# A change to a kernel

A Trainium2 kernel in Tile. Each change is traced through the code before it is run; then its result is given, and at the end why.

## The inputs

From the reference program:

~~~python
D_MODEL = 1024
BATCH = 1
SEQ = 512
DEPTH = 2
N_MIXERS = 2
CONV_CHANNELS = D_MODEL
CONV_WIDTH = 31
HEAD_DIM = 64
HEADS_PER_GROUP = 4
DILATION_PAIRS = ((128, 1), (512, 4), (2048, 16))
N_GROUPS = len(DILATION_PAIRS)
N_HEADS = N_GROUPS * HEADS_PER_GROUP
D_ATTN = N_HEADS * HEAD_DIM
N_BUCKETS = 32
REL_MAX_DISTANCE = 2048
D_FF = -(-8 * D_MODEL // (3 * 256)) * 256
EPS = 1e-6
N_CONV_LAYERS = (DEPTH + 1) // 2
N_ATTN_LAYERS = DEPTH // 2
NEG_INF = -1e30
DEPTH_2 = 1
RET_HEADS = 8
DSA_HEADS = 8
RET_WIDTH = RET_HEADS * HEAD_DIM
DSA_WIDTH = DSA_HEADS * HEAD_DIM
MIX_WIDTH = RET_WIDTH + DSA_WIDTH
IDX_HEADS = 8
IDX_DIM = 64
TOPK_MAX = 256
RET_CHUNK = 128
Q_BLOCK = 128
D_FF_2 = 2816
CONV_WIDTH_2 = 3
ROPE_THETA = 10000.0
IN_SIZES = (RET_WIDTH, RET_WIDTH, RET_WIDTH, RET_WIDTH,
            DSA_WIDTH, HEAD_DIM, HEAD_DIM,
            IDX_HEADS * IDX_DIM, IDX_DIM, IDX_HEADS)
_drawn_inputs = setup_inputs
def setup_inputs(seed=0):
    out = dict(first_inputs(seed))
    for name, value in second_inputs(seed + 1).items():
        if name != "x":
            out[name + "_2"] = value
    return out
def setup_inputs(seed=0):
    import zlib
    import numpy as np
    out = dict(_drawn_inputs(seed))
    spreads = {}
    factors = {'conv_b_pw1': 2.685,
     'conv_ln_b': 3.103,
     'mix_norm_post_2': 3.507,
     'ffn_norm_pre_2': 3.483,
     'ffn_norm_post_2': 5.084,
     'conv_b_2': 7.058}
    for name, (base, spread) in spreads.items():
        noise = np.random.default_rng([zlib.crc32(name.encode()), seed]).standard_normal(out[name].shape)
        drawn = base * np.exp(spread * noise) if base else spread * noise
        out[name] = __import__('jax').numpy.asarray(drawn.astype(out[name].dtype))
    for name, factor in factors.items():
        out[name] = (out[name] * factor).astype(out[name].dtype)
    return out
~~~

## The kernel

This version passes the check below. Parts that the changes do not touch are left out, as marked.

~~~python
import math
import numpy as np
import concourse.bass as bass
import concourse.tile as tile
from concourse import mybir
F32 = mybir.dt.float32
F32R = mybir.dt.float32r
AF = mybir.ActivationFunctionType
ALU = mybir.AluOpType
AX = mybir.AxisListType
PSUM = bass.MemoryType.PSUM
P = 128
T = 512
D = 1024
KD = D // P
FF = 2816
MF = FF // P
HALF = MF // 2
EPS = 1e-6
NEG = -1e30
CW = 31
HD = 64
DIL = ((128, 1), (512, 4), (2048, 16))
NRET = 8
FULL = slice(0, T)
HALVES = (slice(0, T // 2), slice(T // 2, T))
ACC = ALU.add
MUL = ALU.mult
SUB = ALU.subtract
UW = CW - 1 + T + 1
PE_GROUPS = [8, 0, 0, 4, 5, 8, 8, 8]
VEC = {}
def _layout():
    o = 0
    for n, w in (("nm0", 8), ("nf0", 8), ("nm1", 8), ("nf1", 8), ("fin", 8), ("bpw1", 16), ("wdw", 8 * CW), ("wdq", 8 * 32), ("bdw", 8),
                 ("lng", 8), ("lnb", 8), ("bpw2", 8), ("pre2", 8), ("post2", 8), ("fpre2", 8), ("fpost2", 8),
                 ("cw", 3 * 2 * MF), ("cb", 2 * MF)):
        VEC[n] = (o, w)
        o += w
    return o
NV = _layout()
def t5_bucket(dist):
    n = np.maximum(dist, 0)
    nf = np.maximum(n, 1).astype(np.float32)
    large = 16 + (np.log(nf / np.float32(16)) / np.float32(math.log(2048 / 16)) * np.float32(16)).astype(np.int32)
    return np.where(n < 16, n, np.minimum(large, 31))
def const_arrays():
    c = {}
    c["ident"] = np.eye(P, dtype=np.float32)
    c["quad"] = np.ascontiguousarray(np.tile(np.eye(32, dtype=np.float32), (4, 1)))
    oh = np.zeros((32, 3, 384), np.float32)
    inv = np.full((4, 3, 384), 8 * NEG, np.float32)
    e = np.arange(383)
    dist = 255 - e
    for g, (w, d) in enumerate(DIL):
# ... lines 56 to 64 left out
def block2_consts():
    c = {}
    inv = 10000.0 ** (-np.arange(0, HD, 2, dtype=np.float32) / HD)
    ang = np.arange(T, dtype=np.float32)[:, None] * inv[None, :].astype(np.float32)
    cos, sin = np.cos(ang).T.astype(np.float32), np.sin(ang).T.astype(np.float32)
    c["ropeC"] = np.ascontiguousarray(np.tile(cos, (4, 1)))
    c["ropeS"] = np.ascontiguousarray(np.concatenate([-sin, sin, -sin, sin], 0))
    lg = np.log(1.0 - 2.0 ** (-5.0 - np.arange(NRET, dtype=np.float64)))
    pos = np.arange(P)
    diff = pos[None, :] - pos[:, None]
    dec = np.where(diff >= 0, np.exp(lg[:, None, None] * np.maximum(diff, 0)), 0.0) * HD ** -0.5
    order = [0, 2, 4, 6, 1, 3, 5, 7]
    c["decT"] = np.ascontiguousarray(dec[order].transpose(1, 0, 2)).astype(np.float32)
    head = np.arange(P) // HD
    c["bdiag"] = (head[:, None] == head[None, :]).astype(np.float32)
    xi = np.exp(lg[:, None] * (pos + 1.0)[None, :])
    c["xi"] = np.stack([xi[2 * k + head] for k in range(4)], 1).astype(np.float32)
    c["zeta"] = np.ascontiguousarray((np.exp(lg[:, None] * (P - 1.0 - pos)[None, :]) * HD ** -0.5).T).astype(np.float32)
    gc = np.exp(lg * P)
    c["gamC"] = np.stack([gc[2 * k + head] for k in range(4)], 1).astype(np.float32)
    i = np.arange(P)
    c["causal"] = np.where(i[None, :] <= i[:, None], 0.0, 8 * NEG).astype(np.float32)
    return c
def _units_m(w, pad=None):
    k, n = w.shape
    return np.ascontiguousarray(w.reshape(k // P, P, n // P, P).transpose(2, 1, 0, 3)).reshape(n // P, P, k)
def _units_pair(a, b):
    ua, ub = _units_m(a), _units_m(b)
    return np.ascontiguousarray(np.stack([ua, ub], 1)).reshape(-1, P, a.shape[0])
def _units_down(w):
    k, n = w.shape
    blk = w.reshape(2, HALF, P, 2, 512).transpose(0, 3, 1, 2, 4).reshape(2, 2 * HALF // 2, 2, P, 512)
    return np.ascontiguousarray(blk.transpose(0, 1, 3, 2, 4)).reshape(2, HALF, P, 1024)
def _cols(v):
    return np.ascontiguousarray(v.reshape(-1, P).T)
def prep(inp):
    f = lambda n: np.asarray(inp[n])
    a = {}
    a["xT"] = np.ascontiguousarray(f("x")[0].T).reshape(KD, P, T)
    w = f("conv_w_pw1")[0]
    a["w_pw1"] = _units_pair(w[:, :D], w[:, D:])
# ... lines 106 to 113 left out
    v = vc.reshape(2, 4, P, 3, 256).transpose(3, 0, 2, 1, 4)
    a["w_v"] = np.ascontiguousarray(v).reshape(6, P, 1024)
    a["w_o"] = _units_m(f("attn_w_o")[0])
    a["rel"] = np.ascontiguousarray(f("rel_bias"))
    w = f("w_in_2")[0]
    rq, rk, rv, rg, aq, ak, av, iq, ik, iw = np.split(w, np.cumsum([512, 512, 512, 512, 512, 64, 64, 512, 64])[:9], 1)
    qk = [m for c in range(4) for m in (rq[:, c * P:(c + 1) * P], rk[:, c * P:(c + 1) * P])]
    a["w_f2"] = _units_m(np.concatenate([ik, ak, iq] + qk + [aq, rg], 1))
# ... lines 122 to 128 left out
    def put(n, x):
        o, wd = VEC[n]
        vec[:, o:o + wd] = x
# ... lines 132 to 154 left out
class Kern:
    def __init__(self, tc, A, O, stop=None):
        self.tc, self.nc, self.A, self.O, self.stop = tc, tc.nc, A, O, stop
        self.NR, self.NH = 3, 5
    def weight_order(self):
        A = self.A
        u = []
        def all_of(n, lo=0, hi=None):
            for i in range(lo, A[n].shape[0] if hi is None else hi):
                u.append(A[n][i])
        all_of("w_pw1")
        all_of("w_pw2")
        def ffn(l):
            for h in range(2):
                all_of(f"w_gu{l}", h * 2 * HALF, (h + 1) * 2 * HALF)
                for i in range(HALF):
                    u.append(A[f"w_dn{l}"][h, i])
# ... lines 172 to 189 left out
    def start_stream(self):
        self.units = self.weight_order()
        self.upos = 0
        self.ready = []
    def _prep_unit(self):
        if self.upos >= len(self.units):
            return
        src = self.units[self.upos]
        self.upos += 1
        n = src.shape[-1]
        nc = self.nc
        raw = self.wp.tile([P, 1024], F32, tag="raw", name="raw", bufs=self.NR)
        nc.sync.dma_start(raw[:, :n], src)
        h = self.wp.tile([P, 1024], F32R, tag="wh", name="wh", bufs=self.NH)
        nc.scalar.activation(h[:, :n], raw[:, :n], AF.Copy)
        lo = self.wp.tile([P, 1024], F32R, tag="wl", name="wl", bufs=self.NH)
        nc.vector.tensor_tensor(lo[:, :n], raw[:, :n], h.bitcast(F32)[:, :n], op=SUB)
        self.ready.append((h, lo))
    def unit(self):
        self._prep_unit()
        return self.ready.pop(0)
    def v(self, name, i):
        o = VEC[name][0] + i
        return self.vec[:, o:o + 1]
    def tmp(self, name="t", dt=F32, bufs=None, cols=T):
        return self.tp.tile([P, cols], dt, tag=name, name=name, **({} if bufs is None else {"bufs": bufs}))
    def psb(self, shape=None, name="mm"):
        return self.pp.tile(shape or [P, T], F32, tag="mm", name=name, bufs=6)
    def aux(self, shape=None, name="aux"):
        return self.pp.tile(shape or [P, T], F32, tag="aux", name=name, bufs=2)
    def mm3(self, ps, lh, ll, rh, rl, start, stop):
        nc = self.nc
        nc.tensor.matmul(ps, lh, rh, start=start, stop=False, skip_group_check=True)
        nc.tensor.matmul(ps, lh, rl, start=False, stop=False, skip_group_check=True)
        nc.tensor.matmul(ps, ll, rh, start=False, stop=stop, skip_group_check=True)
    def split(self, src, h, l):
        self.nc.scalar.activation(h, src, AF.Copy)
        self.nc.vector.tensor_tensor(l, src, h.bitcast(F32), op=SUB)
    def prod_m(self, nm, rh, rl, evac, first=1, K=KD, fh=False, lh=0):
        i = 0
        while i < nm:
            if i == 0:
                g, halves = first, fh
            elif lh and i == nm - lh:
                g, halves = lh, True
            else:
                g, halves = 1, False
            ws = [[] for _ in range(g)]
            for sl in (HALVES if halves else (FULL,)):
                if halves:
                    banks = [self.psb() for _ in range((g + 1) // 2)]
                    ps = [banks[j // 2][:, HALVES[j % 2]] for j in range(g)]
                else:
                    ps = [self.psb() for _ in range(g)]
                for k in range(K):
                    for j in range(g):
                        if k % 8 == 0 and len(ws[j]) == k // 8:
                            ws[j].append(self.unit())
                        wh, wl = ws[j][k // 8]
                        s = slice((k % 8) * P, (k % 8 + 1) * P)
                        self.mm3(ps[j], wh[:, s], wl[:, s], rh[k][:, sl], rl[k][:, sl],
                                 k == 0 and (j % 2 == 0 or not halves), k == K - 1)
                for j in range(g):
                    evac(i + j, ps[j], sl)
            i += g
    def sq_start(self):
        self.sqacc = [None, None]
        self.sqlast = [None, None]
    def sq_add(self, src, which=0, sl=FULL, last=False):
        nc = self.nc
        n = sl.stop - sl.start
# ... lines 261 to 280 left out
    def colsum(self, ps, which=0, sl=FULL, col=0, fresh=True):
        nc = self.nc
        acc, last = self.sqacc[which][0], self.sqlast[which]
        nb = (sl.stop - sl.start) // P
        for b in range(nb):
            t = sl.start + b * P
            nc.tensor.matmul(ps[:, col + b:col + b + 1], acc[:, t:t + P], self.ones[:, 0:1], start=fresh and b == 0,
                             stop=last is None, skip_group_check=True)
        if last is not None:
            for b in range(nb):
                nc.tensor.matmul(ps[:, col + b:col + b + 1], last[:, b * P:(b + 1) * P], self.ones[:, 0:1], start=False,
                                 stop=True, skip_group_check=True)
    def rstd_of(self, ps, n=4, dim=D):
        nc = self.nc
        m = self.sp.tile([P, n], F32, tag="ms", name="ms", bufs=2)
        nc.vector.tensor_scalar(m, ps, 1.0 / dim, EPS, op0=MUL, op1=ACC)
        r = self.sp.tile([P, n], F32, tag="rs", name="rs", bufs=4)
        nc.gpsimd.tensor_tensor(r, m, self.mhalf[:, 0:1].to_broadcast([P, n]), op=ALU.pow)
        return r
    def tok_bcast(self, r, out=None, copy=True):
        nc = self.nc
        n = r.shape[-1]
        ps = self.aux()
        for b in range(n):
            nc.tensor.matmul(ps[:, b * P:(b + 1) * P], r[:, b:b + 1].to_broadcast([P, P]), self.ident, start=True,
                             stop=True)
        if not copy:
            return ps[:, :n * P]
        if out is None:
            out = self.tmp("rstdB", bufs=1)
        nc.scalar.activation(out[:, :n * P], ps[:, :n * P], AF.Copy)
        return out
    def rms_finish(self, sl=FULL, copy=True):
        ps = self.aux()
        nb = (sl.stop - sl.start) // P
        self.colsum(ps, sl=sl)
        r = self.rstd_of(ps[:, 0:nb], nb)
        return r, self.tok_bcast(r, copy=copy)
    def alloc_hl(self, h, l, c):
        if c % 4 == 0:
            self.h4 = self.ap.tile([P, 4, T], F32R, tag="xh", name="h4")
            self.l4 = self.ap.tile([P, 4, T], F32R, tag="xl", name="l4")
        h[c], l[c] = self.h4[:, c % 4], self.l4[:, c % 4]
    def feed(self, c, gname, sl=FULL, x=None, sq=True, last=False):
        nc = self.nc
        x = self.x[c] if x is None else x
        g = self.v(gname, c)
        if sl.start == 0:
            self.alloc_hl(self.xh, self.xl, c)
        h, l = self.xh[c], self.xl[c]
        nc.scalar.activation(h[:, sl], x[:, sl], AF.Copy, scale=g)
        nc.vector.scalar_tensor_tensor(l[:, sl], x[:, sl], g, h.bitcast(F32)[:, sl], op0=MUL, op1=SUB)
        if sq:
            self.sq_add(x[:, sl], sl=sl, last=last)
    def ffn_tail(self, gate, up, mids):
        nc = self.nc
        mid = self.tmp("t")
        nc.vector.tensor_tensor(mid, gate, up, op=MUL)
        h = self.mp.tile([P, T], F32R, tag="mh", name="mh")
        l = self.mp.tile([P, T], F32R, tag="ml", name="ml")
        self.split(mid, h, l)
        mids.append((h, l))
# ... lines 343 to 362 left out
    def ffn1_chunk(self, i, ps, sl):
        nc = self.nc
        t = self.tmp("t")
        nc.vector.tensor_tensor(t, ps, self.rB, op=MUL)
        if i % 2 == 0:
            s = self.tmp("sg", bufs=2)
            nc.scalar.activation(s, t, AF.Silu)
            self.gate = s
        else:
            self.ffn_tail(self.gate, t, self.mids)
    def ffn_last(self, after):
        def f(c, ps, half):
            self.nc.vector.tensor_tensor(self.x[c], ps, self.x[c], op=ACC)
            if half == 1:
                after(c)
        return f
    def conv_layer(self):
        nc = self.nc
        tc = self.tc
        with tc.tile_pool(name="conv", bufs=1) as cp:
            a_t, us, self.U, self.W = {}, {}, {}, {}
            def pw1(i, ps, sl):
# ... lines 385 to 394 left out
                u = cp.tile([P, UW], F32, tag="u", name="u", bufs=6)
# ... lines 396 to 409 left out
            muB, rB = cp.tile([P, T], F32, name="muB"), cp.tile([P, T], F32, name="rB2")
# ... lines 411 to 415 left out
            def pw2(c, ps, sl):
                nc.vector.scalar_tensor_tensor(self.x[c][:, sl], ps, self.v("bpw2", c), self.x[c][:, sl], op0=ACC, op1=ACC)
                self.feed(c, "nf0", sl)
# ... lines 419 to 421 left out
    def shifts(self, c, u, cp):
        nc = self.nc
        scr = self.dp.tile([P, UW], F32, name=f"uscr{c}")
        nc.sync.dma_start(scr, u)
        U = cp.tile([P, 4, UW - 3], F32, tag="U", name="U", bufs=3)
# ... lines 427 to 429 left out
        W = cp.tile([P, 32, 32], F32, tag="W", name="W", bufs=2)
# ... lines 431 to 434 left out
    def wtap(self, c, j):
        o = VEC["wdw"][0] + c * CW + j
        return self.vec[:, o:o + 1]
    def dw(self, c, u, cp, vs, sl=FULL, ps=None, last=False):
# ... lines 439 to 441 left out
        if sl.start == 0:
            vs[c] = cp.tile([P, T], F32, tag=f"v{c}", name=f"v{c}")
        vt = vs[c][:, sl]
        if ng:
            if ps is None:
                ps = self.psb()
            U, W = self.U[c], self.W[c]
# ... lines 449 to 462 left out
        if c == 0:
# ... lines 464 to 466 left out
            self.sh = cp.tile([P, T], F32, tag="shift", name="shift")
# ... lines 468 to 472 left out
        if c == 0:
            self.qacc = cp.tile([P, T], F32, tag="qacc", name="qacc")
            nc.scalar.activation(self.qacc, vt, AF.Square)
            self.vacc = cp.tile([P, T], F32, tag="vacc", name="vacc")
# ... lines 477 to 485 left out
    def ln(self, vs, cp, sl, muB, rB):
# ... lines 487 to 494 left out
        st = self.sp.tile([P, 8], F32, tag="lnst", name="lnst", bufs=2)
        nc.vector.tensor_scalar(st[:, 0:nb], ps[:, 0:nb], 1.0 / D, None, op0=MUL)
        m2 = self.sp.tile([P, 4], F32, tag="lnm2", name="lnm2", bufs=2)
        nc.vector.tensor_tensor(m2[:, :nb], st[:, 0:nb], st[:, 0:nb], op=MUL)
        var = self.sp.tile([P, 4], F32, tag="lnvar", name="lnvar", bufs=2)
        nc.vector.scalar_tensor_tensor(var[:, :nb], ps[:, 4:4 + nb], 1.0 / D, m2[:, :nb], op0=MUL, op1=SUB)
        nc.vector.tensor_scalar(var[:, :nb], var[:, :nb], EPS, None, op0=ACC)
        r = self.sp.tile([P, 4], F32, tag="rs", name="rs", bufs=4)
        nc.gpsimd.tensor_tensor(r[:, :nb], var[:, :nb], self.mhalf[:, 0:1].to_broadcast([P, nb]), op=ALU.pow)
        if t0 == 0:
            warm = self.sp.tile([P, 1], F32, name="warm")
# ... lines 506 to 517 left out
    def attn_bias(self, bp):
        nc, A = self.nc, self.A
        rel = bp.tile([32, 12], F32, name="rel")
        nc.scalar.dma_start(rel, A["rel"])
        oh = bp.tile([32, 3, 384], F32, name="onehot")
        nc.scalar.dma_start(oh, A["onehot"])
        inv = bp.tile([4, 3, 384], F32, name="inval")
        nc.scalar.dma_start(inv, A["inval"])
        fr = self.dp.tile([12, 384], F32, name="fr")
        for g in range(3):
            ps = self.aux([P, T])
            nc.tensor.matmul(ps[0:4, 0:384], rel[:, g * 4:(g + 1) * 4], oh[:, g], start=True, stop=True)
            f = bp.tile([4, 384], F32, tag="frow", name="frow", bufs=2)
            nc.vector.scalar_tensor_tensor(f, ps[0:4, 0:384], 8.0, inv[:, g], op0=MUL, op1=ACC)
            nc.scalar.dma_start(fr[g * 4:(g + 1) * 4, :], f)
        self.fr = self.dp.tile([12, P, 384], F32, name="frr")
        nc.gpsimd.dma_start(self.fr, fr[:, None, :].to_broadcast([12, P, 384]))
    def bias_tiles(self, bp):
        nc = self.nc
        self.bias = []
        for g in range(3):
            lo = 0 if g == 0 else 128
            n = 256 - lo
            bt = bp.tile([P, 4, n], F32, name=f"bias{g}")
            row = self.fr[g * 4, 0]
            src = bass.AP(row.tensor, row.offset + P - 1 + lo, [[383, P], [384 * P, 4], [1, n]])
            nc.gpsimd.dma_start(bt, src)
            self.bias.append(bt)
    def tok_view(self, ap, g):
        return ap.rearrange("(b p) c -> p b c", p=P) if g == 0 else ap.rearrange("(p b) c -> p b c", b=4)
    def perm(self, ap):
        return ap.rearrange("p (i r) -> p r i", r=4)
# ... lines 550 to 584 left out
        per = 256 if g == 0 else 128
# ... lines 586 to 606 left out
    def v_steps(self, g):
        nc = self.nc
        w = [self.unit() for _ in range(2)]
        vt = self.vt[g] = self.bp.tile([P, 4, 256], F32, tag="vt", name="vt", bufs=3)
        def stat(t, b):
            return t[:, b * P:(b + 1) * P] if g == 0 else self.perm(t)[:, b, :]
# ... lines 613 to 625 left out
    def combine(self):
        nc, sp = self.nc, self.sp
        sc = self.dp.tile([T, 24], F32, name="stats")
# ... lines 629 to 631 left out
        cb = sp.tile([P, 2, 4, 24], F32, name="cb")
# ... lines 633 to 635 left out
        m = sp.tile([P, 8, 4], F32, name="cm")
        nc.vector.tensor_tensor(m, c[:, :, 0, 0], c[:, :, 1, 0], op=ALU.min)
        nc.vector.tensor_tensor(m, m, c[:, :, 2, 0], op=ALU.min)
        e = sp.tile([P, 3, 8, 4], F32, name="ce")
# ... lines 640 to 642 left out
        d = sp.tile([P, 3, 8, 4], F32, name="cd")
# ... lines 644 to 647 left out
        rc = sp.tile([P, 8, 4], F32, name="crc")
        nc.vector.reciprocal(rc, d[:, 0])
        for g in range(3):
            o = 4 * min(g, 1)
            w = sp.tile([P, 4, 4], F32, name=f"cw{g}")
# ... lines 653 to 679 left out
        po = self.psb()
# ... lines 681 to 696 left out
    def aslot(self, name, dt=F32):
        return self.bp.tile([P, T], dt, tag="slot", name=name, bufs=27)
    def attention_layer(self):
        nc, tc = self.nc, self.tc
        self.qs, self.ks, self.prob, self.vt, self.oh, self.ol = {}, {}, {}, {}, {}, {}
        with tc.tile_pool(name="attn", bufs=1) as bp:
            self.bp = bp
            self.r0, self.rB = self.rms_finish()
            rscr = self.dp.tile([T, 1], F32, name="rscr")
            nc.sync.dma_start(rscr.rearrange("(b p) c -> p b c", p=P), self.r0[:, :, None])
            t = self.sp.tile([P, 4, 1], F32, name="rperm")
# ... lines 708 to 710 left out
            self.st = self.sp.tile([P, 3, 4, 2, 4], F32, name="st")
            def evac(i, ps, sl):
                g, kind, pair = i // 4, (i // 2) % 2, i % 2
                self.qk_evac(g, kind, pair, ps)
            def scores(g):
                for h in range(4):
                    self.scores(g, h)
# ... lines 718 to 740 left out
            def last(c, ps, sl):
                nc.vector.tensor_tensor(self.x[c], ps, self.x[c], op=ACC)
                self.feed(c, "nf1")
            oh, ol = dict(self.oh), dict(self.ol)
            self.prod_m(8, oh, ol, last, first=4, K=6)
    def between(self, c):
        nc = self.nc
        self.sq_add(self.x[c])
        nc.scalar.activation(self.x[c], self.x[c], AF.Copy, scale=self.v("fin", c))
        self.feed(c, "pre2", sq=False)
        self.sq_add(self.x[c], 1)
        self.spill(c, self.x[c])
    def spill(self, c, x):
        if c == 0:
            self.xs = {}
        self.xs[c] = self.dp.tile([P, T], F32, name=f"xs{c}")
        self.nc.gpsimd.dma_start(self.xs[c], x)
    def b2_norm(self):
        nc = self.nc
        ps = self.aux()
        self.colsum(ps)
        self.colsum(ps, 1, col=4, fresh=False)
        r1 = self.rstd_of(ps[:, 0:4])
        m = self.bp.tile([P, 4], F32, name="b2m")
# ... lines 765 to 767 left out
        self.r12 = self.bp.tile([P, 4], F32, name="r12")
        nc.vector.tensor_tensor(self.r12, r1, r2, op=MUL)
        self.rB = self.tok_bcast(self.r12)
        self.r1B = self.bp.tile([P, T], F32, name="r1B")
        self.tok_bcast(r1, self.r1B)
    def slot(self, name="sl", dt=F32):
        return self.bp.tile([P, T], dt, tag="slot", name=name, bufs=31)
    def rope(self, ps, out=None):
        nc = self.nc
        raw, sw = self.tmp("t"), self.bp.tile([P, T], F32, tag="rp", name="sw", bufs=4)
        nc.scalar.activation(raw, ps, AF.Copy)
        for q in range(4):
            o = 32 * (q ^ 1)
            nc.scalar.dma_start(sw[32 * q:32 * q + 32, :], raw[o:o + 32, :])
        nc.vector.tensor_tensor(raw, raw, self.cr, op=MUL)
        nc.gpsimd.tensor_tensor(sw, sw, self.sr, op=MUL)
        out = raw if out is None else out
        nc.vector.tensor_tensor(out, raw, sw, op=ACC)
        return out
    def stack_q(self, nat):
        nc = self.nc
        q0, q1, lo = self.slot("qs", F32R), self.slot("qs", F32R), self.slot("lo")
        a, b = slice(0, 64), slice(64, 128)
        nc.scalar.activation(q0, nat, AF.Copy)
        nc.scalar.activation(q1[a], nat[b], AF.Copy)
        nc.vector.tensor_tensor(lo, nat, q0.bitcast(F32), op=SUB)
        nc.scalar.activation(q0[b], lo[a], AF.Copy)
        nc.scalar.activation(q1[b], lo[b], AF.Copy)
        return [q0, q1]
    def ik_evac(self, ps):
        nc = self.nc
        nat = self.rope(ps)
        self.kk = []
        for hh in range(2):
            a, b = (slice(0, 64), slice(64, 128)) if hh == 0 else (slice(64, 128), slice(0, 64))
            kh, kl = self.slot("kh", F32R), self.slot("kl", F32R)
            nc.scalar.activation(kh[a], nat[a], AF.Copy)
            nc.scalar.activation(kh[b], nat[a], AF.Copy)
            nc.vector.tensor_tensor(kl[a], nat[a], kh[a].bitcast(F32), op=SUB)
            nc.scalar.activation(kl[b], kl[a].bitcast(F32), AF.Copy)
            self.kk.append((kh, kl))
    def q_evac(self, out):
        def f(i, ps, sl):
            out.extend(self.stack_q(self.rope(ps)))
        return f
    def rqk_evac(self, i, ps, sl):
        t = self.slot("rqk")
        self.rope(ps, t)
        (self.rk if i % 2 else self.rq).append(t)
    def rg_evac(self, c, ps):
        t = self.tmp("t")
        self.nc.vector.tensor_tensor(t, ps, self.rB, op=MUL)
        s = self.slot("gate")
        self.nc.scalar.activation(s, t, AF.Silu)
        self.sg.append(s)
    def ia_proj(self):
        nc, bp = self.nc, self.bp
        wh, wl = self.unit()
        ps = self.psb()
        for k in range(KD):
            s = slice(k * 72, (k + 1) * 72)
            self.mm3(ps[:72], wh[:, s], wl[:, s], self.xh[k], self.xl[k], k == 0, k == KD - 1)
        self.ia = self.slot("ia")
        nc.vector.tensor_tensor(self.ia[:72], ps[:72], self.rB[:72], op=MUL)
    def ia_turn(self):
        nc, bp, t = self.nc, self.bp, self.ia
        pt = self.psb()
        for b in range(4):
            nc.tensor.transpose(pt[:, b * 72:(b + 1) * 72], t[:72, b * P:(b + 1) * P], self.ident[:72, :72])
        self.iw = bp.tile([P, 4, 8], F32, name="iw")
        self.av = bp.tile([P, 4, 64], F32, name="av")
        pv = pt[:, 0:288].rearrange("p (b c) -> p b c", b=4)
        nc.vector.tensor_scalar(self.iw, pv[:, :, 0:8], 8 ** -0.5 * 64 ** -0.5, None, op0=MUL)
        nc.vector.tensor_copy(self.av, pv[:, :, 8:72])
    def rv_steps(self):
        nc = self.nc
        ps = [self.psb() for _ in range(4)]
        for k in range(KD):
            if k % 2 == 0:
                wh, wl = self.unit()
            s = slice((k % 2) * 512, (k % 2) * 512 + 512)
            for b in range(4):
                xh, xl = self.xh[k][:, b * P:(b + 1) * P], self.xl[k][:, b * P:(b + 1) * P]
                self.mm3(ps[b], xh, xl, wh[:, s], wl[:, s], k == 0, k == KD - 1)
            if k % 2:
                yield
        self.rv = []
        for b in range(4):
            v = self.slot("rv")
            nc.scalar.activation(v, ps[b], AF.Copy, scale=self.r12[:, b:b + 1])
            self.rv.append(v)
    def index_steps(self):
        nc, bp = self.nc, self.bp
        kh, kl = self.kk[0]
        self.isc = {}
        for tb in range(1, 4):
            n = (tb + 1) * P
            w = self.isc[tb] = bp.tile([P, n], F32, name=f"isc{tb}")
            for h in range(8):
                q = self.iq[h]
                ps = self.psb()
                nc.tensor.matmul(ps[:, :n], q[:, tb * P:(tb + 1) * P], kh[:, :n], start=True, stop=False)
                nc.tensor.matmul(ps[:, :n], q[:, tb * P:(tb + 1) * P], kl[:, :n], start=False, stop=True)
                r = self.tmp("t")
                nc.scalar.activation(r[:, :n], ps[:, :n], AF.Relu)
                if h == 0:
                    nc.vector.tensor_scalar(w, r[:, :n], self.iw[:, tb, h:h + 1], None, op0=MUL)
                else:
                    nc.vector.scalar_tensor_tensor(w, r[:, :n], self.iw[:, tb, h:h + 1], w, op0=MUL, op1=ACC)
                if h == 7:
                    nc.vector.tensor_tensor(w[:, tb * P:], w[:, tb * P:], self.causal, op=ACC)
                yield
    def topk_steps(self):
        nc = self.nc
        for tb in range(1, 4):
            w = self.isc[tb]
            for r in range(16):
                m8 = self.bp.tile([P, 8], F32, tag="m8", name="m8", bufs=4)
                nc.vector.max(m8, w)
                nc.vector.match_replace(w, m8, w, -3e38)
                if r == 15:
                    nc.vector.tensor_scalar(w, w, -2.9e38, 8 * NEG, op0=ALU.is_gt, op1=MUL)
                    self.sel[tb] = w
                yield
    def ret_a(self, n):
        nc = self.nc
        tok = slice(n * P, (n + 1) * P)
        r = {}
        if n > 0:
            r["q"] = self.slot("rqx")
            for c in range(4):
                nc.gpsimd.tensor_tensor(r["q"][:, c * P:(c + 1) * P], self.rq[c][:, tok], self.xi[:, c], op=MUL)
        r["s"] = []
        for q in range(2):
            ps = self.psb()
            a = slice(q * 64, q * 64 + 64)
            for i in range(4):
                nc.tensor.matmul(ps[:, i * P:(i + 1) * P], self.rk[i][a, tok], self.rq[i][a, tok], start=True, stop=True)
            s = self.slot("sT")
            nc.vector.tensor_tensor(s, ps, self.decT[:, 4 * q:4 * q + 4].rearrange("p h c -> p (h c)"), op=MUL)
            r["s"].append(s)
        self.ret[n] = r
        if n < 3:
            pk = self.psb()
            for c in range(4):
                nc.tensor.transpose(pk[:, c * P:(c + 1) * P], self.rk[c][:, tok], self.ident)
            kz = r["kz"] = self.slot("kz")
            nc.vector.tensor_tensor(kz.rearrange("p (h d) -> p h d", h=8), pk.rearrange("p (h d) -> p h d", h=8),
                                    self.zeta[:, :, None].to_broadcast([P, 8, HD]), op=MUL)
    def ret_state(self, n):
        nc, r = self.nc, self.ret[n]
        r["R"] = self.R
        if n < 3:
            kz = r["kz"]
            pst = self.psb()
            for c in range(4):
                s = slice(c * P, (c + 1) * P)
                nc.tensor.matmul(pst[:, s], kz[:, s], self.rv[n][:, s], start=True, stop=True)
            Rn = self.tmp("sqacc", bufs=2)
            nc.vector.tensor_tensor(Rn.rearrange("p (c d) -> p c d", c=4), pst.rearrange("p (c d) -> p c d", c=4),
                                    self.bdiag[:, None, :].to_broadcast([P, 4, P]), op=MUL)
            if self.R is not None:
                for c in range(4):
                    s = slice(c * P, (c + 1) * P)
                    nc.vector.scalar_tensor_tensor(Rn[:, s], self.R[:, s], self.gam[:, c:c + 1], Rn[:, s], op0=MUL,
                                                   op1=ACC)
            self.R = Rn
    def ret_b(self, n):
        nc, sp = self.nc, self.sp
        r = self.ret.pop(n)
        po = self.psb()
        for c in range(4):
            s = slice(c * P, (c + 1) * P)
            if n > 0:
                nc.tensor.matmul(po[:, s], r["q"][:, s], r["R"][:, s], start=True, stop=False, skip_group_check=True)
            for h in (2 * c, 2 * c + 1):
                nc.tensor.matmul(po[:, h * HD:(h + 1) * HD], r["s"][h % 2][:, c * P:(c + 1) * P],
                                 self.rv[n][:, h * HD:(h + 1) * HD], start=n == 0, stop=True, skip_group_check=True)
        q = self.tmp("sq", bufs=2)
        nc.scalar.activation(q, po, AF.Square)
        ss = self.bp.tile([P, 8], F32, tag="rss", name="rss", bufs=2)
        nc.vector.tensor_reduce(ss, q.rearrange("p (h d) -> p h d", h=8), axis=AX.X, op=ACC)
        rs = self.rstd_of(ss, 8, HD)
        o = self.slot("ro")
        nc.vector.tensor_tensor(o.rearrange("p (h d) -> p h d", h=8), po.rearrange("p (h d) -> p h d", h=8),
                                rs[:, :, None].to_broadcast([P, 8, HD]), op=MUL)
        self.ro[n] = o
    def ret_out(self, n):
        nc = self.nc
        o = self.ro.pop(n)
        pt = self.psb()
        tok = slice(n * P, (n + 1) * P)
        for c in range(4):
            nc.tensor.transpose(pt[:, c * P:(c + 1) * P], o[:, c * P:(c + 1) * P], self.ident)
        y = self.tmp("t")
        for c in range(4):
            s = slice(c * P, (c + 1) * P)
            nc.vector.tensor_tensor(y[:, s], pt[:, s], self.sg[c][:, tok], op=MUL)
        for c in range(4):
            s = slice(c * P, (c + 1) * P)
            nc.scalar.activation(self.oh[c][:, tok], y[:, s], AF.Copy)
            nc.vector.tensor_tensor(self.ol[c][:, tok], y[:, s], self.oh[c].bitcast(F32)[:, tok], op=SUB)
    def dsa_s(self, tb, heads):
        nc, sp = self.nc, self.sp
        n = (tb + 1) * P
        kh, kl = self.kk[1]
        if heads[0] == 0:
            self.dst[tb] = [self.bp.tile([P, 8], F32, tag=t, name=t, bufs=4) for t in ("dm", "dden")]
            self.pr[tb] = []
        m, den = self.dst[tb]
        per = (4, 2, 4, 4)[tb]
        for h in heads:
            if h % per == 0:
                if tb < 2:
                    self.prt = self.slot("pr")
                else:
                    self.prt = self.ap.tile([P, 4 * T], F32, tag="xh" if tb == 2 else "xl", name="pr")
            o = (h % per) * n
            p = self.prt[:, o:o + n]
            q = self.aq[h]
            ps = self.psb()
            nc.tensor.matmul(ps[:, :n], q[:, tb * P:(tb + 1) * P], kh[:, :n], start=True, stop=False)
            nc.tensor.matmul(ps[:, :n], q[:, tb * P:(tb + 1) * P], kl[:, :n], start=False, stop=True)
# ... lines 991 to 993 left out
        if heads[-1] == 7:
            rd = self.bp.tile([P, 8], F32, tag="drd", name="drd", bufs=4)
# ... lines 996 to 998 left out
    def dsa_o(self, tb):
        nc = self.nc
        n = tb + 1
        pr = self.pr.pop(tb)
        tok = slice(tb * P, (tb + 1) * P)
        po = self.psb()
        def turned(k):
            out = []
            for q in range(2):
                ps = self.psb()
                for c in range(4):
                    nc.tensor.transpose(ps[:, c * P:(c + 1) * P], pr[2 * c + q][:, k * P:(k + 1) * P], self.ident)
                pT = self.bp.tile([P, T], F32, tag="rp", name="pT", bufs=4)
                if q:
                    nc.vector.tensor_copy(pT, ps)
                else:
                    nc.scalar.activation(pT, ps, AF.Copy)
                out.append(pT)
            return out
        nxt = turned(0)
        for k in range(n):
# ... lines 1020 to 1022 left out
            for q in range(2):
                nc.tensor.matmul(po[64 * q:64 * q + 64, :], self.av[:, k], cur[q], start=k == 0, stop=k == n - 1,
                                 skip_group_check=True)
        for c in range(4):
            s = slice(c * P, (c + 1) * P)
            nc.scalar.activation(self.oh[4 + c][:, tok], po[:, s], AF.Copy)
            nc.vector.tensor_tensor(self.ol[4 + c][:, tok], po[:, s], self.oh[4 + c].bitcast(F32)[:, tok], op=SUB)
    def mix2(self):
        nc, tc, A = self.nc, self.tc, self.A
        with tc.tile_pool(name="mix2", bufs=1) as bp:
            self.bp = bp
            def const(name, shape):
                t = bp.tile(shape, F32, name=name)
                nc.gpsimd.dma_start(t, A[name])
                return t
            self.cr, self.sr = const("ropeC", [P, T]), const("ropeS", [P, T])
            self.b2_norm()
            if self.stop == "b1":
                return self.dump2([(self.reload(c), None) for c in range(KD)])
            nc.vector.tensor_tensor(self.cr, self.cr, self.rB, op=MUL)
            nc.vector.tensor_tensor(self.sr, self.sr, self.rB, op=MUL)
            self.causal, self.zeta = const("causal", [P, P]), const("zeta", [P, 8])
            self.iq, self.aq, self.rq, self.rk, self.sg = [], [], [], [], []
            self.sel = {0: self.causal}
            prod = lambda n, evac, first=1: self.prod_m(n, self.xh, self.xl, evac, first=first)
            iq = self.q_evac(self.iq)
            prod(5, lambda i, ps, sl: iq(i, ps, sl) if i else self.ik_evac(ps), 4)
            self.ia_proj()
            prod(3, self.rqk_evac)
            self.ia_turn()
            self.decT, self.xi = const("decT", [P, 8, P]), const("xi", [P, 4, P])
            self.bdiag, self.gam = const("bdiag", [P, P]), const("gamC", [P, 4])
            index = self.index_steps()
            for i in range(3):
                for _ in range(8):
                    next(index)
                prod(1, lambda _, ps, sl: self.rqk_evac(i + 1, ps, sl))
            for _ in index:
                pass
            topk = self.topk_steps()
            def take(n):
                for _ in range(n):
                    next(topk, None)
            take(4)
            for i in range(2):
                prod(1, lambda _, ps, sl: self.rqk_evac(i, ps, sl))
                take(3)
            for _ in self.rv_steps():
                take(4)
            self.R, self.ret, self.ro, self.pr, self.dst = None, {}, {}, {}, {}
            aq = self.q_evac(self.aq)
            for i in range(4):
                prod(1, aq)
# ... lines 1076 to 1088 left out
            take(99)
            self.oh = {c: self.slot("oh", F32R) for c in range(KD)}
            self.ol = {c: self.slot("ol", F32R) for c in range(KD)}
            self.ret_out(0)
            self.ret_out(1)
# ... lines 1094 to 1102 left out
            self.dsa_o(3)
            if self.stop in ("ret", "att"):
                o = 4 if self.stop == "att" else 0
                return self.dump2([(self.oh[c % 4 + o].bitcast(F32), self.ol[c % 4 + o].bitcast(F32)) for c in range(KD)])
# ... lines 1107 to 1128 left out
    def reload(self, c):
        x = self.slot("xr")
        self.nc.gpsimd.dma_start(x, self.xs[c])
        self.nc.gpsimd.tensor_tensor(x, x, self.r1B, op=MUL)
        return x
    def ffn2(self):
        nc, tc = self.nc, self.tc
        with tc.tile_pool(name="mid2", bufs=MF) as self.mp:
# ... lines 1137 to 1140 left out
            def chunk(i, ps, sl):
# ... lines 1142 to 1156 left out
                else:
                    nc.vector.tensor_tensor(t, self.gate, t, op=MUL)
                    h = self.mp.tile([P, T], F32R, tag="mh", name="mh")
                    l = self.mp.tile([P, T], F32R, tag="ml", name="ml")
# ... lines 1161 to 1164 left out
            for c in range(KD):
                if c % 4 == 0:
                    x4 = self.ap.tile([P, 4, T], F32, tag="xl", name="x4")
                    y4 = self.ap.tile([P, 4, T], F32, tag="xh", name="y4")
# ... lines 1169 to 1172 left out
            def last(c, ps, sl):
                nc.scalar.activation(ys[c][:, sl], ps, AF.Copy, scale=self.v("fpost2", c))
                self.sq_add(ps, sl=sl, last=c == KD - 1)
                if c < KD - 1:
                    return
                rB = self.rms_finish(sl, copy=False)[1]
                for c in range(KD):
                    y, x = ys[c][:, sl], xr[c][:, sl]
                    nc.vector.tensor_tensor(y, y, rB, op=MUL)
                    (nc.gpsimd if c % 3 == 0 else nc.vector).tensor_tensor(x, x, y, op=ACC)
                    (nc.sync if c % 2 else nc.scalar).dma_start(self.O["outT"][c][:, sl], x)
            self.prod_m(KD, [m[0] for m in mids], [m[1] for m in mids], last, K=MF, lh=1)
    def dump2(self, pairs):
        for c, (a, b) in enumerate(pairs):
            if b is not None:
                t = self.tmp("t")
                self.nc.vector.tensor_tensor(t, a, b, op=ACC)
                a = t
            self.nc.scalar.dma_start(self.O["outT"][c], a)
    def start(self):
        nc, A = self.nc, self.A
        self.vec = self.cp.tile([P, NV], F32, name="vec")
        nc.sync.dma_start(self.vec[:, 0:8], A["vec"][:, 0:8])
        self.ones = self.cp.tile([P, 1], F32, name="ones")
        nc.vector.memset(self.ones, 1.0)
        self.onesP = self.cp.tile([P, P], F32, name="onesP")
        nc.vector.memset(self.onesP, 1.0)
        self.mhalf = self.cp.tile([P, 1], F32, name="mhalf")
# ... lines 1201 to 1204 left out
        for c in range(KD):
            t = self.xp.tile([P, T], F32, name=f"x{c}")
# ... lines 1207 to 1212 left out
        for _ in range(self.NH - 3):
            self._prep_unit()
        self.ident = self.cp.tile([P, P], F32, name="ident")
        nc.gpsimd.dma_start(self.ident, A["ident"])
        self.quad = self.cp.tile([P, 32], F32, name="quad")
        nc.gpsimd.dma_start(self.quad, A["quad"])
    def dump(self):
        for c in range(KD):
            self.nc.scalar.dma_start(self.O["outT"][c], self.x[c])
    def run(self):
        tc = self.tc
        with tc.tile_pool(name="const", bufs=1) as self.cp, tc.tile_pool(name="w", bufs=1) as self.wp, \
                tc.tile_pool(name="act", bufs=2) as self.ap, tc.tile_pool(name="tmp", bufs=5) as self.tp, \
                tc.tile_pool(name="small", bufs=1) as self.sp, tc.tile_pool(name="ps", bufs=1, space=PSUM) as self.pp, \
                tc.tile_pool(name="dram", bufs=1, space=bass.MemoryType.DRAM) as self.dp:
            self.xh, self.xl = {}, {}
            with tc.tile_pool(name="x", bufs=1) as self.xp:
# ... lines 1230 to 1235 left out
    def block1(self):
# ... lines 1237 to 1241 left out
        with tc.tile_pool(name="b0", bufs=1) as bp:
            self.attn_bias(bp)
        with tc.tile_pool(name="mid", bufs=12) as self.mp:
# ... lines 1245 to 1252 left out
        with tc.tile_pool(name="mid1", bufs=12) as self.mp:
# ... lines 1254 to 1258 left out
_NAMES = ["x", "norm_mix", "norm_ffn", "final_norm", "conv_w_pw1", "conv_b_pw1", "conv_w_dw", "conv_b_dw", "conv_ln_g",
# ... lines 1260 to 1262 left out
def kernel(**inputs):
# ... lines 1264 to 1268 left out
    for name, a in laid.items():
        a = np.ascontiguousarray(a)
        arrays[f"in_{name}_dram"] = a
        A[name] = nc.dram_tensor(f"in_{name}_dram", a.shape, mybir.dt.from_np(a.dtype), kind="ExternalInput").ap()
    out = nc.dram_tensor("out_0_dram", (KD, P, T), F32, kind="ExternalOutput").ap()
# ... lines 1274 to 1279 left out
~~~

## The check

Each version is built for the chip and then run in the instruction-level simulator with its race detector on. The run must end, and the outputs must be finite and agree with the reference within bounds. A version can fail by a data race, a semaphore race, a deadlock, NaN or inf, wrong values, a read of memory that it has not written, or a refusal by the build. The simulator fills memory that was never written with NaN and refuses most reads of bytes that still belong to an earlier tile. Tile gives a tile its slot at its first write; tiles of one tag take their slots in the order in which the code first writes them, while other ready work may be reordered; a deadlock over slots is found when the kernel is built. The race detector takes semaphore waits and drains, with what follows from them, as order. Queue order serves between TensorE's matmuls and transposes, except in the row-tile case below; on another engine it does not order a compute instruction's write after an earlier compute instruction's read, whatever the distance. It also counts as data races, when nothing orders them, two engines on one PSUM bank and 32-partition quadrant, reads included; two matmuls from different row tiles of one tiling mode into one bank and quadrant; and two Pool instructions in which different Q7 cores both read or both write the same 16 partitions, the cores being counted from each operand's start partition. A wait on an engine's compute instruction covers its earlier compute instructions. Most reads of SBUF or PSUM bytes last written under another tensor's name are refused, padding included.

## Change 1, to the kernel above

~~~diff
--- before.py
+++ after.py
@@ -76,7 +76,6 @@
     order = [0, 2, 4, 6, 1, 3, 5, 7]
     c["decT"] = np.ascontiguousarray(dec[order].transpose(1, 0, 2)).astype(np.float32)
     head = np.arange(P) // HD
-    c["bdiag"] = (head[:, None] == head[None, :]).astype(np.float32)
     xi = np.exp(lg[:, None] * (pos + 1.0)[None, :])
     c["xi"] = np.stack([xi[2 * k + head] for k in range(4)], 1).astype(np.float32)
     c["zeta"] = np.ascontiguousarray((np.exp(lg[:, None] * (P - 1.0 - pos)[None, :]) * HD ** -0.5).T).astype(np.float32)
@@ -203,7 +202,7 @@
         h = self.wp.tile([P, 1024], F32R, tag="wh", name="wh", bufs=self.NH)
         nc.scalar.activation(h[:, :n], raw[:, :n], AF.Copy)
         lo = self.wp.tile([P, 1024], F32R, tag="wl", name="wl", bufs=self.NH)
-        nc.vector.tensor_tensor(lo[:, :n], raw[:, :n], h.bitcast(F32)[:, :n], op=SUB)
+        self.prep = nc.vector.tensor_tensor(lo[:, :n], raw[:, :n], h.bitcast(F32)[:, :n], op=SUB).ins
         self.ready.append((h, lo))
     def unit(self):
         self._prep_unit()
@@ -912,8 +911,9 @@
             for c in range(4):
                 nc.tensor.transpose(pk[:, c * P:(c + 1) * P], self.rk[c][:, tok], self.ident)
             kz = r["kz"] = self.slot("kz")
-            nc.vector.tensor_tensor(kz.rearrange("p (h d) -> p h d", h=8), pk.rearrange("p (h d) -> p h d", h=8),
-                                    self.zeta[:, :, None].to_broadcast([P, 8, HD]), op=MUL)
+            for h in range(8):
+                s = slice(h * HD, (h + 1) * HD)
+                nc.scalar.activation(kz[:, s], pk[:, s], AF.Copy, scale=self.zeta[:, h:h + 1])
     def ret_state(self, n):
         nc, r = self.nc, self.ret[n]
         r["R"] = self.R
@@ -923,34 +923,37 @@
             for c in range(4):
                 s = slice(c * P, (c + 1) * P)
                 nc.tensor.matmul(pst[:, s], kz[:, s], self.rv[n][:, s], start=True, stop=True)
-            Rn = self.tmp("sqacc", bufs=2)
-            nc.vector.tensor_tensor(Rn.rearrange("p (c d) -> p c d", c=4), pst.rearrange("p (c d) -> p c d", c=4),
-                                    self.bdiag[:, None, :].to_broadcast([P, 4, P]), op=MUL)
+            Rn = self.bp.tile([P, 4, HD], F32, tag="R", name="R", bufs=2)
             if self.R is not None:
-                for c in range(4):
-                    s = slice(c * P, (c + 1) * P)
-                    nc.vector.scalar_tensor_tensor(Rn[:, s], self.R[:, s], self.gam[:, c:c + 1], Rn[:, s], op0=MUL,
-                                                   op1=ACC)
+                nc.vector.tensor_tensor(Rn, self.R, self.gam[:, :, None].to_broadcast([P, 4, HD]), op=MUL)
+            for q in range(2):
+                a = slice(64 * q, 64 * q + 64)
+                new = pst.rearrange("p (c d) -> p c d", c=4)[a, :, a]
+                if self.R is None:
+                    nc.scalar.activation(Rn[a], new, AF.Copy)
+                else:
+                    nc.vector.tensor_tensor(Rn[a], new, Rn[a], op=ACC)
             self.R = Rn
     def ret_b(self, n):
         nc, sp = self.nc, self.sp
         r = self.ret.pop(n)
         po = self.psb()
-        for c in range(4):
-            s = slice(c * P, (c + 1) * P)
+        for h in range(8):
+            c, q = divmod(h, 2)
+            a, t, s = slice(64 * q, 64 * q + 64), slice(c * P, (c + 1) * P), slice(h * HD, (h + 1) * HD)
             if n > 0:
-                nc.tensor.matmul(po[:, s], r["q"][:, s], r["R"][:, s], start=True, stop=False, skip_group_check=True)
-            for h in (2 * c, 2 * c + 1):
-                nc.tensor.matmul(po[:, h * HD:(h + 1) * HD], r["s"][h % 2][:, c * P:(c + 1) * P],
-                                 self.rv[n][:, h * HD:(h + 1) * HD], start=n == 0, stop=True, skip_group_check=True)
+                nc.tensor.matmul(po[:, s], r["q"][a, t], r["R"][a, c], start=True, stop=False, skip_group_check=True)
+            nc.tensor.matmul(po[:, s], r["s"][q][:, t], self.rv[n][:, s], start=n == 0, stop=True, skip_group_check=True)
         q = self.tmp("sq", bufs=2)
-        nc.scalar.activation(q, po, AF.Square)
         ss = self.bp.tile([P, 8], F32, tag="rss", name="rss", bufs=2)
-        nc.vector.tensor_reduce(ss, q.rearrange("p (h d) -> p h d", h=8), axis=AX.X, op=ACC)
+        for h in range(8):
+            s = slice(h * HD, (h + 1) * HD)
+            nc.scalar.activation(q[:, s], po[:, s], AF.Square, accum_out=ss[:, h:h + 1])
         rs = self.rstd_of(ss, 8, HD)
         o = self.slot("ro")
-        nc.vector.tensor_tensor(o.rearrange("p (h d) -> p h d", h=8), po.rearrange("p (h d) -> p h d", h=8),
-                                rs[:, :, None].to_broadcast([P, 8, HD]), op=MUL)
+        for h in range(8):
+            s = slice(h * HD, (h + 1) * HD)
+            nc.scalar.activation(o[:, s], po[:, s], AF.Copy, scale=rs[:, h:h + 1])
         self.ro[n] = o
     def ret_out(self, n):
         nc = self.nc
@@ -1051,7 +1054,7 @@
             prod(3, self.rqk_evac)
             self.ia_turn()
             self.decT, self.xi = const("decT", [P, 8, P]), const("xi", [P, 4, P])
-            self.bdiag, self.gam = const("bdiag", [P, P]), const("gamC", [P, 4])
+            self.gam = const("gamC", [P, 4])
             index = self.index_steps()
             for i in range(3):
                 for _ in range(8):
@@ -1061,8 +1064,9 @@
                 pass
             topk = self.topk_steps()
             def take(n):
-                for _ in range(n):
-                    next(topk, None)
+                with tc.issue_after(self.prep):
+                    for _ in range(n):
+                        next(topk, None)
             take(4)
             for i in range(2):
                 prod(1, lambda _, ps, sl: self.rqk_evac(i, ps, sl))
~~~

### Trace

1. The hunks, in order.
- `block2_consts`: the constant `bdiag` is dropped.
- `_prep_unit`: the VectorE subtract into `lo` is kept as `self.prep`.
- `ret_a`: `kz` is written by eight ScalarE copies of 64 columns from PSUM tile `pk`, scale `self.zeta[:, h:h + 1]`.
- `ret_state`: `Rn` becomes [128, 4, 64] fp32 in `bp`, tag "R", `bufs=2`, filled from diagonal blocks of `pst`.
- `ret_b`, matmuls: a loop over eight heads into PSUM tile `po`, with a K=64 matmul from partitions `a`, then a K=128 matmul.
- `ret_b`, tail: Square with `accum_out` into `ss`, and scaled copies into `o`, on ScalarE.
- `mix2`: `self.bdiag` is no longer loaded.
- `take`: top-k steps are traced under `tc.issue_after(self.prep)`.

2. `bdiag`. Its printed uses were the `const` load and the product in `ret_state`, and both go. `head` still serves `xi` and `gamC`.

3. `self.prep` and `take`. Can the new edges close a cycle? `self.prep` is the latest subtract traced by `_prep_unit`, so it precedes the `max` and `match_replace` instructions in program order, and the edges point forward. It needs a "wl" slot, released by matmuls of earlier units, which need "mm" banks freed by earlier evacuations. No printed evacuation reads `isc` or `m8`. `isc` is written on VectorE in `index_steps` before the first `take(4)`. Mix2 lines 1076 to 1088 are left out. On the printed lines every edge runs with program order, so no cycle forms.

4. `kz`. Head h=0 writes columns 0:64 with `zeta[:, 0:1]`, h=3 writes 192:256, h=7 writes 448:512. `pk` has tokens on partitions after the transposes, and `zeta` is [128, 8] indexed by token, so the per-partition scale equals the old broadcast. ScalarE reads PSUM legally, and the scale is an fp32 [128, 1] SBUF pointer, written by the `const("zeta", ...)` DMA. All 512 columns are written before `ret_state` reads them.

5. `ret_state`, values. Block c of `pst` is `kz[:, s].T @ rv[n][:, s]`, with rows for the key dims of heads 2c and 2c+1 and columns for their value dims. `[a, :, a]` with q=0 takes partitions 0:64, columns c·128+0:64; q=1 takes partitions 64:128, columns c·128+64:128. These are the blocks `bdiag` kept.
- n=0: two ScalarE copies write `Rn[0:64]` and `Rn[64:128]`, the whole tile.
- n=1, 2: `Rn = R * gam` over all partitions, then `Rn[a] += new`. That instruction has one PSUM input and one SBUF input, both starting at partition 64q.
- n=3: only `r["R"] = self.R`.
The recurrence matches the old one.

6. `ret_state`, slots and space. Three "R" tiles share two slots. The third, at n=2, needs the first released, whose last reader is `ret_b(1)`. The call order sits in left-out lines of mix2 and is not guessed. Space: 2 × 4 × 64 × 4 = 2048 bytes per partition added, 512 removed with `bdiag`, net 1536 bytes in `bp`. The total cannot be formed from the printed lines.

7. `ret_b`, accumulation flags. `po` is [128, 512] fp32, one bank, and every matmul writes 128 partitions, so all four quadrants.
- n=0: each head has one matmul with `start=True`, and nothing accumulates.
- n=1, h=0: `start=True` writes columns 0:64, then `start=False` adds the intra-chunk term there.
- h=1: `start=True` clears the bank's bits and writes 64:128, then the add follows.
- h=7: the same on 448:512.
The Trainium skill, page "PSUM — Partial Sum Buffer", states that a first matmul clears bits and not data. Each group closes before the next opens, so finished columns keep their sums. Shapes: `r["q"][a, t]` is [64, 128], `r["R"][a, c]` is [64, 64], and the output is [128, 64]. Both operands start at partition 64q. The values agree with the old masked product.

8. `ret_b`, row tiles. The line is `nc.tensor.matmul(po[:, s], r["q"][a, t], r["R"][a, c], start=True, ...)`. The Trainium skill, page "TensorE: Matmul & The Clock Gate", takes the row tile from the start partition of the operands in SBUF. For n=1 the TensorE stream into the bank of `po` is:
- h=0: K=64 at row 0, columns 0:64; then K=128, columns 0:64.
- h=1: K=64 at row 64, columns 64:128; then K=128.
- h=2: K=64 at row 0, columns 128:192; then K=128.
- h=7: K=64 at row 64, columns 448:512; then K=128.
So the h=0 and h=1 state matmuls come from different row tiles of one tiling mode and write one bank on the same four quadrants.

9. What orders them? The K=128 matmul between them is ordered with each only by queue order, and it carries no semaphore wait on the h=0 matmul. Tile gives these two TensorE instructions queue order only, and the check excludes queue order across row tiles of one tiling mode that write one bank and quadrant. The waits on the h=1 matmul concern `r["q"]` (GpSimd), `r["R"]` (ScalarE or VectorE) and the bank's release. None of those producers depends on the h=0 matmul of this `po`. ScalarE's `Square` waits on TensorE, but TensorE does not wait on it before h=1, unless the bank tracker places it between, and all sixteen matmuls are traced before any reader. The PSUM page cited in step 7 says different row tiles cannot use one bank at once, and that disjoint columns still collide. The old `ret_b` used only K=128 matmuls on `po`. `ret_a` keeps its two halves apart with `ps = self.psb()` inside `for q in range(2)`, and the new loop has no such split. The pair is unordered in `ret_b(1)`, `ret_b(2)` and `ret_b(3)`. One doubt remains: the detector may treat the full-array matmul in between as a link in a chain of queue order.

10. `ret_b`, tail. Each `Square` writes `q[:, s]` and its sum to `ss[:, h:h + 1]`, covering all eight columns before `rstd_of(ss, 8, HD)` reads them. The sum over 64 columns equals the old `tensor_reduce`. The copies into `o` read `rs`, written on GpSimd, a dependency Tile tracks. ScalarE is now the only reader of `po`, and h=7 ends at column 512.

11. Weighing. The values, shapes and written ranges hold in steps 4, 5, 7 and 10. No printed line forces a build refusal or a deadlock, though the space total, the "R" slot order and the new edges rest partly on left-out lines. The first fault on the printed lines is the pair of K=64 matmuls from rows 0 and 64 into the bank of `po`, with no semaphore between them on any schedule. The forecast is a data race on that PSUM bank, first met in `ret_b(1)` between h=0 and h=1.

Verdict before the run: it fails with a data race (chance of passing: 20 in 100).

### Result

The version failed with a data race.

~~~text
PsumBankConflict: PSUM bank conflict (core 0): PE WRITE(mm_9587) and the earlier PE WRITE(mm_9587) both use PSUM bank 5, partitions 0-31, and nothing orders them: the earlier instruction is PE instruction #5689 and engine PE is only synchronized with PE instructions through #5648. PSUM collision: two Tensor Engine matmuls from different row tiles (stationary operands at SBUF partitions 0 and 64, tiling mode 64x128) write the same PSUM bank quadrant (partitions 0-127 and 0-127) without ordering. The PE array runs different row tiles of one tiling mode concurrently; on trn2 this is NRT error 1004 (PSUM_COLLISION) at 4 or more fp32 columns per matmul and silently wrong sums at 1-2 columns.
Prior Instruction I-9588 :  PE Matmult wait:S[Activation_49]>=705 out=[dt.float32@mm_9587_set:[[512, 128], [1, 64]]] in=[dt.float32@R_9422_set:[[256, 64], [1, 64]], dt.float32@rqx_9425_set:[[512, 64], [1, 128]]] start_tensor_calc=True stop_tensor_calc=False tile_size=(64, 128) tile_position=(0, 0) 
Current Instruction I-9590 :  PE Matmult out=[dt.float32@mm_9587_set+64:[[512, 128], [1, 64]]] in=[dt.float32@R_9422_set+16384:[[256, 64], [1, 64]], dt.float32@rqx_9425_set+32768:[[512, 64], [1, 128]]] start_tensor_calc=True stop_tensor_calc=False tile_size=(64, 128) tile_position=(64, 0) 
~~~

## Trying a fix

Steps 8 and 9 found it: I-9588 (row 0) and I-9590 (row 64) are the h=0 and h=1 state matmuls into `mm_9587`, bank 5; PE #5689 lies past the synchronized #5648. Each row tile needs its own PSUM tile; `ret_a` already does this.

~~~diff
--- before.py
+++ after.py
@@ -938,21 +938,21 @@
         nc, sp = self.nc, self.sp
         r = self.ret.pop(n)
-        po = self.psb()
+        po = [self.psb() for _ in range(2)]
         for h in range(8):
             c, q = divmod(h, 2)
             a, t, s = slice(64 * q, 64 * q + 64), slice(c * P, (c + 1) * P), slice(h * HD, (h + 1) * HD)
             if n > 0:
-                nc.tensor.matmul(po[:, s], r["q"][a, t], r["R"][a, c], start=True, stop=False, skip_group_check=True)
-            nc.tensor.matmul(po[:, s], r["s"][q][:, t], self.rv[n][:, s], start=n == 0, stop=True, skip_group_check=True)
+                nc.tensor.matmul(po[q][:, s], r["q"][a, t], r["R"][a, c], start=True, stop=False, skip_group_check=True)
+            nc.tensor.matmul(po[q][:, s], r["s"][q][:, t], self.rv[n][:, s], start=n == 0, stop=True, skip_group_check=True)
         q = self.tmp("sq", bufs=2)
         ss = self.bp.tile([P, 8], F32, tag="rss", name="rss", bufs=2)
         for h in range(8):
             s = slice(h * HD, (h + 1) * HD)
-            nc.scalar.activation(q[:, s], po[:, s], AF.Square, accum_out=ss[:, h:h + 1])
+            nc.scalar.activation(q[:, s], po[h % 2][:, s], AF.Square, accum_out=ss[:, h:h + 1])
         rs = self.rstd_of(ss, 8, HD)
         o = self.slot("ro")
         for h in range(8):
             s = slice(h * HD, (h + 1) * HD)
-            nc.scalar.activation(o[:, s], po[:, s], AF.Copy, scale=rs[:, h:h + 1])
+            nc.scalar.activation(o[:, s], po[h % 2][:, s], AF.Copy, scale=rs[:, h:h + 1])
         self.ro[n] = o
     def ret_out(self, n):
~~~

Even heads now put row 0 matmuls in one bank and odd heads put row 64 matmuls in another; both readers choose the same bank by `h % 2`, and read only written columns. `ret_b` holds two of the six "mm" slots instead of one, with its readers inside the function, so a slot deadlock is unlikely. A later fault that the stopped run did not reach, such as wrong values, remains the main risk. Chance of passing: 87 in 100.

The patched version passed the check.

The run confirms that one PSUM tile per row tile removes the conflict and that the check finds no second fault behind it; nothing was run on a chip. The patch cures the fault: the two K=64 matmuls keep their shapes and write different banks. It gives up one more "mm" slot while `ret_b` holds `po`, and no part of the change. The calls of `ret_b` lie in left-out lines, so that the extra slot causes no deadlock rests on the passing run. A PSUM tile for each row tile is not strictly needed, as the try has it: an order between the row 0 and row 64 matmuls would meet the rule too.

## Why change 1 failed

The rule comes from the message and agrees with the Trainium skill, page "PSUM — Partial Sum Buffer": two row tiles of one tiling mode must not write one bank and quadrant without synchronization. Before the change, the K=128 contraction over a block-diagonal state kept row tiles out of `po`. That page reports error 1004 at four or more columns; whether this pair, with a full-array matmul in between, raises it on a chip was not run.

The trace in hindsight. Steps 8 and 9 decided it: they named the pair that the message reports. One detail of step 9 is off: it speaks of waits on the h=1 matmul, and I-9590 carries none. Its conclusion stands. The failing run settles step 9's doubt: the full-array matmul in between does not chain the order. It also settles the build doubts: space, the "R" slot order of step 6 and the `issue_after` edges of step 3, resting partly on left-out lines, gave no refusal or deadlock. The patched version ran to the output and passed, which bears out the value claims of steps 4, 5 and 10; step 7's flags were confirmed with the heads spread over two banks, not in one.

To carry over. When matmuls of one tiling mode take their operands from different row tiles, as K=64 matmuls at partitions 0 and 64 do, check whether they write one PSUM bank and quadrant with nothing but the queue to order them. To the race detector, a full-array matmul between them in the queue is no ordering.
